# A change to a kernel

A Trainium2 kernel in raw Bass. Each change is traced through the code before it is run; then its result is given, and at the end why.

## The inputs

From the reference program:

~~~python
D_MODEL = 1024
BATCH = 1
SEQ = 1024
DEPTH = 1
DEC_BATCH = 8
DEC_SEQ = 4
PAST_LEN = 8192
PAGE_SIZE = 128
N_META = 16
CONV_CH = D_MODEL // 2
SCONV_K = 3
GDN_HEADS = 4
GDN_DK = 128
GDN_DV = 128
GDN_CONV_K = 4
CHUNK = 64
FFN_HIDDEN = 4 * D_MODEL
EPS = 1e-6
QKV_W = GDN_HEADS * (2 * GDN_DK + GDN_DV)
O_B = 0
O_C = O_B + CONV_CH
O_H = O_C + CONV_CH
O_QKV = O_H + CONV_CH
O_G = O_QKV + QKV_W
O_A = O_G + GDN_HEADS * GDN_DV
O_BETA = O_A + GDN_HEADS
IN_W = O_BETA + GDN_HEADS
MIX_W = CONV_CH + GDN_HEADS * GDN_DV
kernel_name = 'hymba_shortconv_gated_deltanet_step'
_drawn_inputs = setup_inputs
def setup_inputs(seed: int = 0) -> dict:
    key = jax.random.key(seed)
    ks = jax.random.split(key, 20)
    nrm = jax.random.normal
    f32 = jnp.float32
    x_prompt = nrm(ks[0], (BATCH, SEQ, D_MODEL), f32)
    x_sample = nrm(ks[1], (DEC_BATCH, DEC_SEQ, D_MODEL), f32)
    state_conv_a = nrm(ks[2], (DEPTH, DEC_BATCH, SCONV_K - 1, CONV_CH), f32)
    state_conv_qkv = nrm(ks[3], (DEPTH, DEC_BATCH, GDN_CONV_K - 1, QKV_W), f32)
    state_ssm = 0.3 * nrm(ks[4], (DEPTH, DEC_BATCH, GDN_HEADS, GDN_DK, GDN_DV), f32)
    meta_tokens = nrm(ks[5], (N_META, D_MODEL), f32)
    norm_mix = 1.0 + 0.02 * nrm(ks[6], (DEPTH, D_MODEL), f32)
    w_in = nrm(ks[7], (DEPTH, D_MODEL, IN_W), f32) * D_MODEL ** -0.5
    conv_a_w = nrm(ks[8], (DEPTH, SCONV_K, CONV_CH), f32) * SCONV_K ** -0.5
    conv_qkv_w = nrm(ks[9], (DEPTH, GDN_CONV_K, QKV_W), f32) * GDN_CONV_K ** -0.5
    a_log = jnp.log(jax.random.uniform(ks[10], (DEPTH, GDN_HEADS), f32, 1.0, 16.0))
    dt = jnp.exp(jax.random.uniform(ks[11], (DEPTH, GDN_HEADS), f32, np.log(1e-3), np.log(1e-1)))
    dt_bias = dt + jnp.log(-jnp.expm1(-dt))
    gdn_norm = 1.0 + 0.02 * nrm(ks[12], (DEPTH, GDN_DV), f32)
    w_out = nrm(ks[13], (DEPTH, MIX_W, D_MODEL), f32) * MIX_W ** -0.5
    norm_ffn = 1.0 + 0.02 * nrm(ks[14], (DEPTH, D_MODEL), f32)
    w_up = nrm(ks[15], (DEPTH, D_MODEL, FFN_HIDDEN), f32) * D_MODEL ** -0.5
    w_down = nrm(ks[16], (DEPTH, FFN_HIDDEN, D_MODEL), f32) * FFN_HIDDEN ** -0.5
    norm_final = 1.0 + 0.02 * nrm(ks[17], (D_MODEL,), f32)
    return {'x_prompt': x_prompt, 'x_sample': x_sample, 'state_conv_a': state_conv_a,
            'state_conv_qkv': state_conv_qkv, 'state_ssm': state_ssm, 'meta_tokens': meta_tokens,
            'norm_mix': norm_mix, 'w_in': w_in, 'conv_a_w': conv_a_w, 'conv_qkv_w': conv_qkv_w,
            'a_log': a_log, 'dt_bias': dt_bias, 'gdn_norm': gdn_norm, 'w_out': w_out,
            'norm_ffn': norm_ffn, 'w_up': w_up, 'w_down': w_down, 'norm_final': norm_final}
def setup_inputs(seed=0):
    import zlib
    import numpy as np
    out = dict(_drawn_inputs(seed))
    spreads = {}
    factors = {'gdn_norm': 8.0, 'norm_ffn': 3.591, 'norm_final': 2.87}
    for name, (base, spread) in spreads.items():
        noise = np.random.default_rng([zlib.crc32(name.encode()), seed]).standard_normal(out[name].shape)
        drawn = base * np.exp(spread * noise) if base else spread * noise
        out[name] = __import__('jax').numpy.asarray(drawn.astype(out[name].dtype))
    for name, factor in factors.items():
        out[name] = (out[name] * factor).astype(out[name].dtype)
    return out
~~~

## The kernel

This version passes the check below. Parts that the changes do not touch are left out, as marked.

~~~python
from contextlib import ExitStack
import numpy as np
import concourse.bass as bass
from concourse import mybir
ALU = mybir.AluOpType
ACT = mybir.ActivationFunctionType
AX = mybir.AxisListType
F32 = mybir.dt.float32
F32R = mybir.dt.float32r
P = 128
D = 1024
KT = D // P
SEQ, META, NSEQ, LSEQ = 1024, 16, 8, 4
NH = 4
# ... lines 15 to 17 left out
EPS = 1e-6
NS = NSEQ * LSEQ
C0 = NS + META
NT = 1 + SEQ // P
TOK = C0 + SEQ
# ... lines 23 to 28 stand in the diff
O_G = O_QKV + QKVW
O_A = O_G + NH * P
FAR_BELOW = -1e30
SOLVED, SOLVED_SMALL = 32, 16
LEVELS = (5, 6)
# ... lines 34 to 59 left out
def tile_cols(t):
    return (0, C0) if t == 0 else (C0 + (t - 1) * P, P)
def kept_cols(t):
    return (0, NS) if t == 0 else (NS + (t - 1) * P, P)
NG = NH * (NT - 1)
def constants():
    j, i = np.arange(P)[:, None], np.arange(P)[None, :]
    seq = np.where(np.arange(C0) < NS, np.arange(C0) // LSEQ, NSEQ)
    same = seq[:, None] == seq[None, :]
# ... lines 69 to 75 left out
    main[:16, o:o + 2 * NH] = np.tile(np.eye(8), (2, 1))
    row = np.arange(2 * NG)[:, None] % NG
    main[:2 * NG, o + 2 * NH:o + 2 * NH + NT - 1] = np.where(row // NH == np.arange(NT - 1)[None, :], -1, 0)
    main[:2 * NG, o + 2 * NH + NT - 1:] = row % NH == np.arange(NH)[None, :]
# ... lines 80 to 90 left out
def build(nc, x_prompt, x_sample, state_conv_a, state_conv_qkv, state_ssm, meta_tokens, norm_mix, w_in,
# ... lines 92 to 95 left out
    with ctx:
        NY, NSQ = 5, 6
        SLOT = TOK * 4
        R1 = 16512
        RK = R1 + 16 * SLOT
        RYA = RK + 8 * SLOT
# ... lines 102 to 107 left out
        at = {"small": RS}
        def place(name, shape, dt, offset):
            return nc.alloc_sbuf_tensor_at(name, shape, dt, offset=offset)
# ... lines 111 to 118 left out
        def sem(name):
            return ctx.enter_context(nc.semaphore(name))
        ps_pair = [ctx.enter_context(nc.psum_tensor(f"banks{i}", [P, 2, 512], F32)) for i in range(4)]
        ps = [ps_pair[i // 2][:, i % 2, :] for i in range(8)]
        xh = place("xn_high", [P, KT, TOK], F32R, R1)
        xl = place("xn_low", [P, KT, TOK], F32R, R1 + KT * SLOT)
        kf = place("k_feat", [P, NH, TOK], F32, RK)
        vf = place("v_feat", [P, NH, TOK], F32, RK + 16 * SLOT)
        qf = place("q_feat", [P, NH, TOK], F32, RQ)
        ya_h = place("ya_high", [P, NH, TOK], F32R, RYA)
        ya_l = place("ya_low", [P, NH, TOK], F32R, RYA + 4 * SLOT)
        yb_h = place("yb_high", [P, NH, TOK], F32R, RK + 4 * SLOT)
        yb_l = place("yb_low", [P, NH, TOK], F32R, RK)
        hT = place("hT", [P, KT, TOK], F32, RK + 16 * SLOT)
# ... lines 133 to 140 left out
        op_h = [place(f"op_high{i}", [P, 4, HALF], F32R, a) for i, a in enumerate(SLOTS)]
        op_l = [place(f"op_low{i}", [P, 4, HALF], F32R, a + OPB // 2) for i, a in enumerate(SLOTS)]
        op_raw = [place(f"op_raw{i}", [P, 4, HALF], F32, a + OPB // 2) for i, a in enumerate(SLOTS)]
        FIRST_AT = [SLOTS[1 + x // 2] + OPB // 2 * (x % 2) for x in range(NP)]
        op0_h = [place(f"op_first_high{x}", [P, 2, HALF], F32R, a) for x, a in enumerate(FIRST_AT)]
        op0_l = [place(f"op_first_low{x}", [P, 2, HALF], F32R, a + OPB // 4) for x, a in enumerate(FIRST_AT)]
        op0_raw = [place(f"op_first_raw{x}", [P, 2, HALF], F32, a + OPB // 4) for x, a in enumerate(FIRST_AT)]
# ... lines 148 to 153 left out
        x_big = place("x_tok", [P, NT - 1, D], F32, RYA)
        x_small = place("x_tok0", [P, D], F32, RZ)
        square_out = place("square_out", [P, D], F32, RK)
        rows_q = place("rows_q", [28, QKVW], F32, RG)
        rows_a = place("rows_a", [19, CONV], F32, RG + 6144)
        rows_n = place("rows_n", [16, P], F32, RG + 8192)
        ab_raw = place("ab_raw", [P, KT, 8], F32, RG + 3 * SLOT)
# ... lines 161 to 171 stand in the diff
        fold_ab = cm[0:16, 2 * P + 2 * C0:]
        g_picks = place("g_picks", [2 * NG, NT - 1 + NH], F32, RYA + 6 * SLOT + 192)
        tile_pick, head_pick = g_picks[:, 0:NT - 1], g_picks[:, NT - 1:]
        g_pick = place("g_pick", [2 * NG, NT - 1], F32R, RYA + 6 * SLOT + 128)
        g_twice = place("g_twice", [P, 2 * NG], F32, RYA + 6 * SLOT + 256)
        g_high = place("g_high", [2 * NG, P], F32R, RYA + 6 * SLOT + 512)
        g_low = place("g_low", [2 * NG, P], F32R, RYA + 6 * SLOT + 1024)
        g_spread = place("g_spread", [2 * NG, NH * P], F32R, RYA + 7 * SLOT + 1536)
        one = small("one", [P, 1])
# ... lines 181 to 208 left out
        lev = {k: cg[:, P // 2 * i:P // 2 * (i + 1)] for i, k in enumerate(LEVELS)}
# ... lines 210 to 218 left out
        Dm = [place(f"decay{i}", [P, NH * P], F32, RG + a * HB) for i, a in enumerate((0, 1, 4))]
        At_s = [place(f"At_spilled{i}", [P, NH * P], F32, RG + (2 + i) * HB) for i in range(2)]
        gate = [place(f"gate_row{i}", [P, TOK], F32, RG + i * SLOT) for i in range(2)]
        vn = place("vn", [P, NH * P], F32, RG + 2 * SLOT)
        pb = {k: place(f"pairs{k}", [P, NH * P], F32, RG + 2 * SLOT + (2 + i) * HB) for i, k in enumerate(LEVELS)}
        ahead_small = place("ahead_small", [P, C0], F32, RG + 2 * SLOT + 4 * HB)
        assert 4 * HB + 4 * C0 <= 2 * SLOT
        qk0 = place("qk0", [C0, NH * C0], F32, RG + 2 * SLOT + HB)
        RV = RK + 16 * SLOT
# ... lines 228 to 252 left out
        gate_d = scratch("gate_kept_rows", [NH, P, TOK])
        op_d = [scratch(f"ops_kept{b}", [NP, P, n, HALF]) for b, (_, n) in enumerate(BLOCKS)]
# ... lines 255 to 257 left out
        hsq = place("h_squares", [P, TOK], F32, RZ + XS)
        ROW = KEPT * 4
        up_at = (RING, FREE + XS)
        w_up_raw = [place(f"w_up_raw{i}", [P, KT, 2 * P], F32, a) for i, a in enumerate(up_at)]
        s_at = (FREE, FREE + XS + 8192)
        w_up_sum = [place(f"w_up_sum{i}", [P, 4, P], F32, a) for i, a in enumerate(s_at)]
# ... lines 264 to 271 left out
        assert 2 * OPB + 32768 <= 16 * SLOT and s_at[1] + 2048 <= R1
        u_buf = [place(f"u_rows{i}", [P, 2, KEPT], F32, RK + 3 * OPB + 2 * ROW * i) for i in range(2)]
        assert 3 * OPB + 4 * ROW <= 16 * SLOT
# ... lines 275 to 279 left out
        wx_raw = [place(f"w_last_raw{i}", [P, LT, 2 * P], F32, a) for i, a in enumerate(wx_at)]
        wx_l = [place(f"w_last_low{i}", [P, LT, 2 * P], F32R, a) for i, a in enumerate(wx_at)]
# ... lines 282 to 288 left out
        FIN = [t for g in LAST_GROUPS for t in GTILES[g] if t] + [0]
# ... lines 290 to 303 left out
        w_load = [sem("w_load0"), sem("w_load1")]
        w_high = sem("w_high"); w_low = sem("w_low"); acc_done = sem("acc_done")
        acc_read_act = sem("acc_read_act"); acc_read_dve = sem("acc_read_dve")
        z_hist = sem("z_hist"); conv_done = sem("conv_done"); silu_done = sem("silu_done")
        last_cols = sem("last_cols"); last_turned = sem("last_turned"); last_kept = sem("last_kept")
# ... lines 309 to 315 stand in the diff
        g_rows = sem("g_rows"); g_diff = sem("g_diff"); d_exp = sem("d_exp"); kk_made = sem("kk_made"); kk_kept = sem("kk_kept")
        spill_sent = [sem(f"spill_sent{i}") for i in range(5)]; at_sent = [sem("at_sent0"), sem("at_sent1")]
        gathered = sem("gathered"); gathered0 = sem("gathered0"); inverse_set = sem("inverse_set")
        solved = sem("solved"); solved_turned = sem("solved_turned"); solved0 = sem("solved0")
# ... lines 320 to 357 left out
        U_UNIT = {cx: u for u, cx in enumerate(U_SEQ)}
        D_UNIT = {bxp: len(U_SEQ) + u for u, bxp in enumerate(D_SEQ)}
        LAST0 = len(U_SEQ) + len(D_SEQ)
        U_SET = {cx: i for i, cx in enumerate(U_SETS)}
        D_SET = {bxp: len(U_SETS) + i for i, bxp in enumerate(D_SEQ)}
# ... lines 363 to 365 left out
        def unit_tables():
            pairs, reads = [], []
            for u, (c, x) in enumerate(U_SEQ):
# ... lines 369 to 523 left out
        def _(sp):
# ... lines 525 to 553 left out
            def slice_x(f):
# ... lines 555 to 560 left out
                cols, dst = slice(P * f, P * f + P), (xs0, xs)[f % 2]
                sp.dma_start(dst[0:NS, 0, :], xs_v[:, cols]).then_inc(x_slice[f % 2], 16)
                sp.dma_start(dst[:, 1:NT, :], xp_v[:, :, cols]).then_inc(x_slice[f % 2], 16)
# ... lines 564 to 581 left out
            def step(u):
# ... lines 583 to 608 left out
                if u == TILE0["k"]:
                    sp.wait_ge(norms_mid, 2)
# ... lines 611 to 690 left out
            def load_first_op(x):
# ... lines 692 to 694 left out
                sp.dma_start(op0_raw[x][:, :, :], op_d[0][KEPT_OPS.index(PRODUCTS[x][1])]).then_inc(op_load[x // 2 % 2], 16)
# ... lines 696 to 705 left out
            def load_part(b, m):
                k0, n = BLOCKS[b]
                dst = ((w_down_12, w_down_22) if b else (w_first_12, w_first_22))[m]
                sp.wait_ge(w_load[1], (A12_LOADED, A22_LOADED)[m][b] - 16 * n)
                for j in range(n):
                    sp.dma_start(dst[:, j, :, :], w_down_part_v[m, :, k0 + j, :, :]).then_inc(w_load[1], 16)
# ... lines 712 to 781 left out
        def _(pool):
# ... lines 783 to 790 left out
            def split_low(n):
# ... lines 792 to 794 left out
                pool.tensor_tensor(w_l[n % 2][:, :, :], w_raw[n % 2][:, :, :], w_h[n % 2][:, :, :].bitcast(F32),
                                   ALU.subtract).then_inc(w_low, 1)
            for t in range(NT):
                x_power(t)
                if t == 3:
                    pool.wait_ge(ab_hi, 1)
                    pool.tensor_tensor(ab_w[:, :, 8:16], ab_raw[:, :, :], ab_w[:, :, 0:8].bitcast(F32),
                                       ALU.subtract).then_inc(ab_lo, 1)
# ... lines 803 to 851 left out
            def beside():
                pool.wait_ge(norms_mid, 2)
                pool.wait_ge(silu_done, 2 * NH)
                pool.tensor_copy(wq[:, :, :, LSEQ:2 * LSEQ], qf[:, :, 0:NS].rearrange("p h (b r) -> p h b r", r=LSEQ))
                pool.memset(wsT[:, :, NS:C0], 0.0)
                pool.memset(qsT[:, :, NS:C0], 0.0).then_inc(q_beside, 1)
            def decay_states(h):
                pool.wait_ge(sample_made, 1)
# ... lines 860 to 868 stand in the diff
                    history(n)
                if n == 0:
                    pool.wait_ge(x_low, 3 * KT)
                    pick_column()
# ... lines 873 to 897 left out
            def up_sum(c):
                pool.wait_ge(w_load[c % 2], W_UP[c])
                pool.tensor_tensor(up_source(c, "S1"), up_part(c, "A21"), up_part(c, "A22"), ALU.add).then_inc(s_made, 1)
            def up_less_own(c):
                pool.wait_ge(s_made, S_MADE["up", c, "S1"])
                pool.tensor_tensor(up_source(c, "S2"), up_source(c, "S1"), up_part(c, "A11"), ALU.subtract).then_inc(s_made, 1)
            def up_difference(c):
                pool.wait_ge(s_made, S_MADE["up", c, "S1"])
                pool.tensor_tensor(up_part(c, "S3"), up_part(c, "A11"), up_part(c, "A21"), ALU.subtract).then_inc(s_made, 1)
            def up_rest(c):
                pool.wait_ge(s_made, S_MADE["up", c, "S2"])
                pool.tensor_tensor(up_part(c, "S4"), up_part(c, "A12"), up_source(c, "S2"), ALU.subtract).then_inc(s_made, 1)
            def up_low(c, x):
# ... lines 911 to 913 left out
                pool.tensor_tensor(set_l[s % 4][:, :, :], up_source_at(s), set_h[s % 4][:, :, :].bitcast(F32),
                                   ALU.subtract).then_inc(w_low, 1)
            def turned_low(name, j):
                pool.wait_ge(high_s, UP_HIGHS[name][j])
                pool.wait_ge(turned_s, 13 + j)
                pool.tensor_tensor(up_l[name][:, j, :], up_raw[name][:, j, :], up_h[name][:, j, :].bitcast(F32),
                                   ALU.subtract).then_inc(turned_low_s, 1)
# ... lines 921 to 954 left out
            def down_sum(b, pair):
                pool.wait_ge(w_load[0], HALF_LOADED[b])
                pool.wait_ge(w_load[1], A22_LOADED[b])
                pool.tensor_tensor(down_source(b, pair, "S1"), down_source(b, pair, "A21"), down_source(b, pair, "A22"),
                                   ALU.add).then_inc(s_made, 1)
            def down_difference(b, pair):
                pool.wait_ge(s_made, S_MADE[b, pair, "S1"])
                pool.tensor_tensor(down_source(b, pair, "S3"), down_source(b, pair, "A11"), down_source(b, pair, "A21"),
                                   ALU.subtract).then_inc(s_made, 1)
            def down_less_own(b, pair):
                pool.wait_ge(s_made, S_MADE[b, pair, "S1"])
                pool.tensor_tensor(down_source(b, pair, "S2"), down_source(b, pair, "S1"), down_source(b, pair, "A11"),
                                   ALU.subtract).then_inc(s_made, 1)
            def down_rest(b, pair):
                pool.wait_ge(s_made, S_MADE[b, pair, "S2"])
                pool.wait_ge(w_load[1], A12_LOADED[b])
                pool.tensor_tensor(down_source(b, pair, "S4"), down_source(b, pair, "A12"), down_source(b, pair, "S2"),
                                   ALU.subtract).then_inc(s_made, 1)
            def down_low(b, x, pair):
# ... lines 974 to 976 left out
                pool.tensor_tensor(down_set(b, set_l, s), down_source(b, pair, PRODUCTS[x][0]),
                                   down_set(b, set_h, s).bitcast(F32), ALU.subtract).then_inc(w_low, 1)
# ... lines 979 to 1001 left out
            for pair in range(PAIRS):
                pool.wait_ge(w_high, set_made(LAST_SET + pair))
                pool.tensor_tensor(wx_l[pair][:, :, :], wx_raw[pair][:, :, :], wx_h[pair][:, :, :].bitcast(F32),
                                   ALU.subtract).then_inc(w_low, 1)
# ... lines 1006 to 1010 left out
        def _(act):
# ... lines 1012 to 1014 left out
            def split_high(n):
# ... lines 1016 to 1018 left out
                act.activation(w_h[n % 2][:, :, :], w_raw[n % 2][:, :, :], ACT.Copy).then_inc(w_high, 1)
# ... lines 1020 to 1025 left out
            def keep_ab(g):
                c0, w = GROUPS[g]
                act.wait_ge(ab_made, g + 1)
                act.activation(abT[:, c0:c0 + w], ps[7 - g % 2][0:16, 0:w], ACT.Copy).then_inc(ab_kept, 1)
            for t in GTILES[0]:
# ... lines 1031 to 1033 left out
            for m in range(3 * KT):
                g, k = m // KT, m % KT
                c0, w = GROUPS[g]
                act.wait_ge(x_turned, m + 1)
                act.activation(xh[:, k, c0:c0 + w], ps[turn_bank(g, k)][:, 0:w], ACT.Copy,
                               scale=tn[:, k:k + 1]).then_inc(x_high, 1)
                if m == 3:
                    act.wait_ge(s_ahead, 16)
                    act.activation(ab_w[:, :, 0:8], ab_raw[:, :, :], ACT.Copy).then_inc(ab_hi, 1)
# ... lines 1043 to 1056 left out
            def g_exps():
# ... lines 1058 to 1063 left out
                act.activation(sc["egn"][:, :, :], sc["eg"][:, :, :], ACT.Copy, scale=-1.0).then_inc(g_exp, 1)
            def silu(n):
                kind, i, _ = IN_TILES[n]
                dst = {"k": kf, "q": qf, "v": vf}[kind][:, i, :]
                act.wait_ge(conv_done, n + 1)
                act.activation(dst, dst, ACT.Silu).then_inc(silu_done, 1)
            def square(j):
# ... lines 1071 to 1082 stand in the diff
                act.activation(n[:, :, :], n[:, :, :], ACT.Sqrt).then_inc(norms_root, 1)
            def evict(n, g):
                kind, i, _ = IN_TILES[n]
                c0, w = GROUPS[g]
                bank = in_bank(n, g)
                if kind in ("k", "q", "v"):
                    zb = z[n % 2]
                    dst = {"k": kf, "q": qf, "v": vf}[kind][:, i, :]
# ... lines 1091 to 1102 left out
                    if g == 0:
                        act.activation(zb[:, 0:56].rearrange("p (b r) -> p b r", r=7)[:, :, 3:7],
                                       bank[:, 0:NS].rearrange("p (b r) -> p b r", r=LSEQ), ACT.Copy)
                        act.activation(zb[:, 59:59 + w - NS], bank[:, NS:w], ACT.Copy)
                    else:
                        act.activation(zb[:, 59 + c0 - NS:59 + c0 - NS + w], bank[:, 0:w], ACT.Copy)
                    act.activation(dst[:, c0:c0 + w], bank[:, 0:w], ACT.Copy, scale=now).then_inc(acc_read_act, 1)
# ... lines 1110 to 1119 left out
                if kind == "C":
# ... lines 1121 to 1126 left out
                    act.activation(z[0][:, c0:c0 + w], bank[:, 0:w], ACT.Copy).then_inc(acc_read_act, 1)
            def conv_high(n, g):
# ... lines 1129 to 1133 left out
                act.activation(ya_h[:, i, c0:c0 + w], z[1][:, c0:c0 + w], ACT.Copy).then_inc(ya_high_s, 1)
# ... lines 1135 to 1188 left out
            def yb_high(t):
                c0, c = kept_cols(t)
                act.wait_ge(yb_full_s, t + 1)
                act.activation(yb_h[:, :, c0:c0 + c], ybt[:, :, 0:c], ACT.Copy).then_inc(yb_high_s, 1)
# ... lines 1193 to 1255 left out
            def keep_slice(f, g):
# ... lines 1257 to 1261 left out
                act.activation(hT[:, hrow(f), c0:c0 + w], ps[6 + m % 2][:, 0:w], ACT.Copy).then_inc(x_slice_kept, 1)
# ... lines 1263 to 1277 left out
            def turned_high(name, j):
                act.wait_ge(turned_s, 4 * ("T1", "T3", "T2", "T4").index(name) + j + 1)
                act.activation(up_h[name][:, j, :], up_raw[name][:, j, :], ACT.Copy).then_inc(high_s, 1)
            def up_set_high(c, x):
# ... lines 1282 to 1286 left out
                act.activation(set_h[s % 4][:, :, :], up_source(c, name), ACT.Copy).then_inc(w_high, 1)
# ... lines 1288 to 1353 left out
            def down_set_high(b, x, pair):
# ... lines 1355 to 1364 left out
                act.activation(down_set(b, set_h, s), down_source(b, pair, name), ACT.Copy).then_inc(w_high, 1)
            def first_op_high(x):
                act.wait_ge(op_load[x // 2 % 2], FIRST_LOADS[x // 2])
                act.activation(op0_h[x][:, :, :], op0_raw[x][:, :, :], ACT.Copy).then_inc(high_s, 1)
            def op_high(o):
                i = op_slot(o)
                act.wait_ge(op_load[o % 2], op_loads(o))
                act.activation(op_h[i][:, :, :], op_raw[i][:, :, :], ACT.Copy).then_inc(high_s, 1)
            def last_u_high(i):
                act.wait_ge(acc_done, done(D_UNIT[1, 0, PAIRS - 1]))
                act.activation(u_h[:, i, :], u_buf[i // 2][:, i % 2, :], ACT.Copy).then_inc(u_squared, 1)
# ... lines 1376 to 1403 left out
            for pair in range(PAIRS):
                act.activation(wx_h[pair][:, :, :], wx_raw[pair][:, :, :], ACT.Copy).then_inc(w_high, 1)
# ... lines 1406 to 1432 left out
        def _(pe):
# ... lines 1434 to 1445 left out
            pe.transpose(ps[0][:, 0:16], rows_n[:, :], eye[0:16, 0:16]).then_inc(rows_turned, 1)
# ... lines 1447 to 1472 left out
            def made_ab(g):
                w0, w = GROUPS[g]
# ... lines 1475 to 1478 left out
                for k in range(KT):
                    pe.matmul(ps[7 - g % 2][0:16, 0:w], ab_w[:, k, 0:16], xh[:, k, w0:w0 + w], start=(k == 0), stop=False)
                for k in range(KT):
                    ins = pe.matmul(ps[7 - g % 2][0:16, 0:w], ab_w[:, k, 0:16], xl[:, k, w0:w0 + w], start=False,
# ... lines 1483 to 1500 left out
            for f in range(QKVW // P):
                ins = pe.transpose(ps[3][:, 28 * f:28 * f + 28], rows_q[:, P * f:P * f + P], eye[0:28, 0:28])
            for f in range(CONV // P):
                ins = pe.transpose(ps[4][:, 19 * f:19 * f + 19], rows_a[:, P * f:P * f + P], eye[0:19, 0:19])
# ... lines 1505 to 1507 left out
            def turn_last(n, bank):
# ... lines 1509 to 1513 left out
                pe.transpose(ps[bank][0:r, 0:P], last_in[m % 2][:, 0:r], eye).then_inc(last_turned, 1)
            def turn_ab():
                pe.wait_ge(ab_kept, 3)
                for t in range(NT):
                    o, c = tile_cols(t)
                    ins = pe.matmul(ps[5][0:c, 8 * t:8 * t + 8], abT[:, o:o + c], fold_ab, start=True, stop=True)
                ins.then_inc(ab_turned, 1)
            def sum_g():
# ... lines 1522 to 1525 left out
                pe.matmul(ps[5][0:C0, 32:36], upper_s, small_g, start=True, stop=True)
                pe.matmul(ps[5][:, 64:96], one[:, 0:1].to_broadcast([P, P]), big, start=True, stop=True)
                pe.matmul(ps[5][0:C0, 96:100], same_s, small_g, start=True, stop=True)
                pe.matmul(ps[5][:, 128:160], one[0:C0, 0:1].to_broadcast([C0, P]), g_seq[0:C0, :, :],
# ... lines 1530 to 1555 stand in the diff
                if t:
                    pe.wait_ge(g_diff, t)
                else:
                    pe.wait_ge(g_ready, 2)
                if t:
                    if t == 1:
                        pe.wait_ge(g_kept, 8)
                    for h in range(0, NH, 2):
                        hs = slice(P * h, P * h + 2 * P)
# ... lines 1565 to 1572 left out
            def turn_g():
                pe.wait_ge(g_kept, 6)
                pe.transpose(ps[5][0:2 * NG, 256:256 + P], g_twice[:, :], eye).then_inc(g_summed, 1)
            def products_kk(t):
                o, c = tile_cols(t)
# ... lines 1578 to 1585 left out
            def products_qk(t, bank):
                o, c = tile_cols(t)
# ... lines 1588 to 1590 left out
            def turn_k(t, bank):
                o, c = tile_cols(t)
                for h in range(NH):
                    ins = pe.transpose(ps[bank][0:c, P * h:P * h + P], kf[:, h, o:o + c], eye)
# ... lines 1595 to 1600 left out
            def state_of_k(t):
                o, c = tile_cols(t)
                pe.wait_ge(xy_kept, len(LEVELS) * t)
                pe.wait_ge(s_kept, t)
                for h in range(NH):
                    hs = slice(P * h, P * h + P)
                    ins = pe.matmul(ps[L_BANK][:, hs], kf[:, h, o:o + c], S[:, hs], start=True, stop=True)
                ins.then_inc(w_made, 1)
            def level_p(t, k):
                m = len(LEVELS) * (t - 1) + LEVELS.index(k)
# ... lines 1611 to 1847 left out
            for g in range(2):
                bank_free(0, g)
                pe.wait_ge(yb_low_s, GTILES[g][-1] + 1)
# ... lines 1851 to 1988 left out
        def _(dve):
# ... lines 1990 to 1994 left out
            def mean_x(t):
                dve.wait_ge(x_sq, t + 1)
                dve.tensor_scalar(ssx[0:rows(t), t:t + 1], ssx[0:rows(t), t:t + 1], 1.0 / D, EPS, ALU.mult,
                                  ALU.add).then_inc(x_ms, 1)
# ... lines 1999 to 2011 left out
            dve.tensor_tensor(w_l[0][:, :, :], w_raw[0][:, :, :], w_h[0][:, :, :].bitcast(F32),
                              ALU.subtract).then_inc(w_low, 1)
            for m in range(3 * KT):
# ... lines 2015 to 2017 left out
                dve.scalar_tensor_tensor(out=xl[:, k, c0:c0 + w], in0=ps[turn_bank(g, k)][:, 0:w], scalar=tn[:, k:k + 1],
                                         in1=xh[:, k, c0:c0 + w].bitcast(F32), op0=ALU.mult,
                                         op1=ALU.subtract).then_inc(x_low, 1)
# ... lines 2021 to 2060 left out
            def ab_first():
# ... lines 2062 to 2066 left out
                link(dve.tensor_tensor(sc["g"][:, :, :], ab[:, :, 0:NH], dtb[:, :].unsqueeze(1).to_broadcast([P, NT, NH]), ALU.add))
                link(dve.tensor_scalar(sc["eg"][:, :, :], sc["g"][:, :, :], -1.0, None, ALU.mult))
                dve.tensor_tensor(sc["eg"][:, :, :], sc["eg"][:, :, :], sc["g"][:, :, :], ALU.max).then_inc(ab_tok, 1)
            def ab_second():
                dve.wait_ge(ab_act, 4)
                link(dve.tensor_scalar(sc["g"][:, :, :], sc["g"][:, :, :], 0.0, None, ALU.max))
                link(dve.tensor_tensor(sc["g"][:, :, :], sc["g"][:, :, :], sc["tmp"][:, :, :], ALU.add))
                link(dve.tensor_tensor(sc["g"][:, :, :], sc["g"][:, :, :], al[:, :].unsqueeze(1).to_broadcast([P, NT, NH]), ALU.mult))
                link(dve.tensor_scalar(sc["g"][:, :, :], sc["g"][:, :, :], -1.0, None, ALU.mult))
                link(dve.tensor_scalar(sc["beta"][:, :, :], sc["beta"][:, :, :], 1.0, None, ALU.add))
# ... lines 2077 to 2080 left out
            def g_keep():
# ... lines 2082 to 2088 left out
                dve.tensor_tensor(sc["egl"][:, 1:NT, :], g3(ps[5][:, 64:96]), sc["gneg"][:, 1:NT, :],
                                  ALU.add).then_inc(g_kept, 1)
                dve.tensor_tensor(sc["egl"][0:C0, 0, :], ps[5][0:C0, 96:100], sc["gneg"][0:C0, 0, :],
                                  ALU.add).then_inc(g_kept, 1)
# ... lines 2093 to 2099 left out
            def spread_g():
                dve.wait_ge(g_summed, 2)
                dve.wait_ge(s_ahead, 64)
                turned = ps[5][0:2 * NG, 256:256 + P]
                dve.tensor_copy(g_pick[:, :], tile_pick)
                link(dve.tensor_copy(g_high[:, :], turned))
                link(dve.tensor_tensor(g_low[:, :], turned, g_high[:, :].bitcast(F32), ALU.subtract))
                for i, part in enumerate((g_high, g_low)):
                    r = slice(NG * i, NG * i + NG)
                    dve.tensor_tensor(h3(g_spread[r, :]), part[r, :].bitcast(F32).unsqueeze(1).to_broadcast([NG, NH, P]),
# ... lines 2110 to 2138 stand in the diff
                link(dve.reciprocal(rk[:, :, :], nk[:, :, :]))
                dve.tensor_tensor(sc["kd_s"][:, :, :], rk[:, :, :], sc["egl"][:, :, :], ALU.mult)
                link(dve.tensor_tensor(c_[:, :, :], rk[:, :, :], sc["beta"][:, :, :], ALU.mult))
                dve.tensor_tensor(p_[:, :, :], c_[:, :, :], rk[:, :, :], ALU.mult).then_inc(norms_done, 1)
                dve.wait_ge(norms_done, 1)
# ... lines 2144 to 2148 left out
            def conv_tap(n, j):
                kind, i, _ = IN_TILES[n]
                f = {"q": 0, "k": NH, "v": 2 * NH}[kind] + i
                dst = {"k": kf, "q": qf, "v": vf}[kind][:, i, :]
# ... lines 2153 to 2155 left out
                tap(z[n % 2], 3, 7, 56, tq[:, f, 24:28], j, 3, dst, begun=True)
# ... lines 2157 to 2161 left out
            def evict_h(n, g):
                i = IN_TILES[n][1]
                c0, w = GROUPS[g]
# ... lines 2165 to 2180 left out
            def evict_b(n, g):
                i = IN_TILES[n][1]
                c0, w = GROUPS[g]
# ... lines 2184 to 2195 left out
            def conv_low(n):
# ... lines 2197 to 2200 left out
                dve.tensor_tensor(ya_l[:, i, 0:KEPT], z[1][:, 0:KEPT], ya_h[:, i, 0:KEPT].bitcast(F32),
                                  ALU.subtract).then_inc(ya_low_s, 1)
# ... lines 2203 to 2228 left out
            def solve_step(tb, inv, tmp, size, j):
                n, m = size - 1 - j, j + 1
                col = tb[:, size * j + j + 1:size * j + size]
                row = inv[:, size * j:size * j + m]
# ... lines 2233 to 2289 left out
            def keep_p(t, k):
# ... lines 2291 to 2296 left out
                dst = pb[k][:, :].rearrange("p (h n two b) -> p h n two b", h=NH, two=2, b=b)[:, :, :, 0, :]
                mask = lev[k].rearrange("p (n b) -> p n b", b=b).unsqueeze(1).to_broadcast([P, NH, P // 2 // b, b])
                dve.tensor_tensor(dst, src, mask, ALU.mult).then_inc(p_kept, 1)
            def keep_xy(t, k):
# ... lines 2301 to 2307 left out
                dve.tensor_tensor(ys, ys, second(made, b), ALU.subtract).then_inc(xy_kept, 1)
# ... lines 2309 to 2328 left out
            def keep_o(t):
# ... lines 2330 to 2334 left out
                dve.tensor_tensor(ob[0:c, :], ps[O_BANK][0:c, :], t1[0:c, :], ALU.add).then_inc(o_kept, 1)
            def norm_o(t):
                c = rows(t)
                dve.wait_ge(o_sq, t + 1)
                dve.tensor_scalar(sc["tmp"][0:c, t, :], sc["sso"][0:c, t, :], 1.0 / P, EPS, ALU.mult,
                                  ALU.add).then_inc(o_ms, 1)
# ... lines 2341 to 2346 left out
            def split_o(t):
                k0, kc = kept_cols(t)
                dve.wait_ge(yb_high_s, t + 1)
                dve.tensor_tensor(yb_l[:, :, k0:k0 + kc], ybt[:, :, 0:kc], yb_h[:, :, k0:k0 + kc].bitcast(F32),
                                  ALU.subtract).then_inc(yb_low_s, 1)
# ... lines 2352 to 2371 left out
            def keep_sample_states(h):
                dve.wait_ge(ss_made, h + 1)
                dve.wait_ge(ss_decayed, h + 1)
                for half, bank in enumerate((O_BANK, S_BANK)):
                    sh = SSs[h // 2][:, h % 2, 4 * half:4 * half + 4, :]
                    dve.tensor_tensor(sh, sh, ps[bank][:, :].rearrange("p (b e) -> p b e", b=4), ALU.add).then_inc(ss_kept, 1)
# ... lines 2378 to 2441 left out
            def split_low(n):
                dve.wait_ge(w_high, n + 1)
                dve.wait_ge(acc_done, 3 * (n - 1))
                dve.tensor_tensor(w_l[n % 2][:, :, :], w_raw[n % 2][:, :, :], w_h[n % 2][:, :, :].bitcast(F32),
                                  ALU.subtract).then_inc(w_low, 1)
            for n in range(N_IN):
                kind, i, _ = IN_TILES[n]
                for g in range(3):
# ... lines 2450 to 2460 left out
                    if u == 7:
                        ab_second()
                    if u == 9:
                        g_keep()
# ... lines 2465 to 2472 stand in the diff
                        keep_norms(0 if u == 17 else 1)
                    if ROWS_AT <= u < ROWS_AT + NT:
                        decay_diff(u - ROWS_AT)
                    if u == 18:
# ... lines 2477 to 2481 left out
                    if u in SMALL_SOLVE:
                        small_solve(SMALL_SOLVE.index(u))
# ... lines 2484 to 2505 left out
            def out_rows(f, g):
# ... lines 2507 to 2512 left out
                dve.tensor_tensor(hc, hc, out_bank(n, g)[:, 0:w], ALU.add).then_inc(acc_read_dve, 1)
# ... lines 2514 to 2517 left out
                else:
                    square = ps[6 + m % 2][:, 0:w]
                    link(dve.tensor_tensor(square, hc, hc, ALU.mult))
                    dve.tensor_tensor(hs_, hs_, square, ALU.add).then_inc(h_sq, 1)
# ... lines 2522 to 2525 left out
            def half_low(name, f, half, count):
                dve.wait_ge(high_s, count)
                dve.scalar_tensor_tensor(out=up_l[name][:, f % 4, :], in0=h_half(f, half), scalar=gain(f),
                                         in1=up_h[name][:, f % 4, :].bitcast(F32), op0=ALU.mult,
                                         op1=ALU.subtract).then_inc(low_s, 1)
            def difference(f):
                dve.tensor_tensor(up_raw["T1"][:, f, :], h_half(f, 0), h_half(f, 1), ALU.subtract).then_inc(turned_s, 1)
            def difference_low(f):
                dve.wait_ge(high_s, 2 * f + 2)
                dve.scalar_tensor_tensor(out=up_l["T1"][:, f, :], in0=up_raw["T1"][:, f, :], scalar=gain(f),
                                         in1=up_h["T1"][:, f, :].bitcast(F32), op0=ALU.mult,
                                         op1=ALU.subtract).then_inc(low_s, 1)
# ... lines 2538 to 2551 left out
            def turned_raw(name, j):
                if name == "T3":
                    dve.wait_ge(high_s, 17 + j)
                    dve.scalar_tensor_tensor(out=up_raw["T3"][:, j, :], in0=h_half(j, 1), scalar=gain(j),
                                             in1=up_raw["T3"][:, j, :], op0=ALU.mult,
                                             op1=ALU.subtract).then_inc(turned_s, 1)
                elif name == "T2":
                    dve.wait_ge(turned_s, 5 + j)
                    dve.scalar_tensor_tensor(out=up_raw["T2"][:, j, :], in0=h_half(j, 0), scalar=gain(j),
                                             in1=up_raw["T3"][:, j, :], op0=ALU.mult,
                                             op1=ALU.subtract).then_inc(turned_s, 1)
                else:
                    dve.wait_ge(turned_s, 9 + j)
                    dve.scalar_tensor_tensor(out=up_raw["T4"][:, j, :], in0=h_half(4 + j, 0), scalar=gain(4 + j),
                                             in1=up_raw["T2"][:, j, :], op0=ALU.mult,
                                             op1=ALU.subtract).then_inc(turned_s, 1)
            def turned_low(name, j):
                dve.wait_ge(high_s, UP_HIGHS[name][j])
                dve.tensor_tensor(up_l[name][:, j, :], up_raw[name][:, j, :], up_h[name][:, j, :].bitcast(F32),
                                  ALU.subtract).then_inc(low_s, 1)
            def mean_h(g):
                c0, w = KEPT_GROUPS[g]
                dve.wait_ge(h_sum, g + 1)
                dve.tensor_scalar(hsq[:, c0:c0 + w], ps[6 + g % 2][:, 0:w], 1.0 / D, EPS, ALU.mult,
                                  ALU.add).then_inc(rstd_mid, 1)
# ... lines 2577 to 2621 left out
            def whole_rows(i):
                u, row = U_UNIT[0, i], i // 4
# ... lines 2624 to 2645 left out
            def turn_u12(c):
                dve.wait_ge(u_squared, 2 * c + 2)
                dve.tensor_tensor(u_half(c, 0, 1), u_half(c, 0, 0), u_half(c, 0, 1), ALU.subtract).then_inc(turned_s, 1)
# ... lines 2649 to 2651 left out
                dve.tensor_tensor(t_tmp["T2"][:, :], u_half(c, 1, 1), u_half(c, 0, 1), ALU.add).then_inc(turned_s, 1)
            def turn_u34(c):
                dve.wait_ge(turned_s, 16 + 4 * c + 2)
                dve.tensor_tensor(t_tmp["T3"][:, :], u_half(c, 0, 0), t_tmp["T2"][:, :], ALU.subtract).then_inc(turned_s, 1)
                dve.tensor_tensor(t_tmp["T4"][:, :], u_half(c, 1, 0), t_tmp["T2"][:, :], ALU.subtract).then_inc(turned_s, 1)
# ... lines 2657 to 2661 left out
            def down_rows(b, x, pair):
# ... lines 2663 to 2665 left out
                for mi, half, sign in (SINGLE_READS[x] if b else (CHAIN_READS[x],)):
                    hc = split(quarter(pair, mi, half))
                    dve.wait_ge(acc_read_dve, read(u - 1))
                    dve.tensor_tensor(hc, hc, both, ALU.add if sign > 0 else ALU.subtract).then_inc(acc_read_dve, 1)
            def first_op_low(x):
                dve.wait_ge(high_s, FIRST_HIGH + x + 1)
                dve.tensor_tensor(op0_l[x][:, :, :], op0_raw[x][:, :, :], op0_h[x][:, :, :].bitcast(F32),
                                  ALU.subtract).then_inc(low_s, 1)
            def op_low(o, part):
                i, rows_ = op_slot(o), slice(2 * part, 2 * part + 2)
                dve.wait_ge(high_s, FIRST_HIGH + NP + o + 1)
                dve.tensor_tensor(op_l[i][:, rows_, :], op_raw[i][:, rows_, :], op_h[i][:, rows_, :].bitcast(F32),
                                  ALU.subtract).then_inc(low_s, 1)
            def last_u_low(i):
                dve.wait_ge(u_squared, 2 * UP_PAIRS + i + 1)
                dve.tensor_tensor(u_l[:, i, :], u_buf[i // 2][:, i % 2, :], u_h[:, i, :].bitcast(F32), ALU.subtract).then_inc(u_scaled, 1)
# ... lines 2682 to 2775 left out
            def last_rows(q):
# ... lines 2777 to 2783 left out
                dve.tensor_tensor(hc, hc, unit_bank(u)[:, 0:w], ALU.add).then_inc(acc_read_dve, 1)
            def mean_square(r):
# ... lines 2786 to 2789 left out
                dve.tensor_scalar(ssx[0:c, t:t + 1], ssx[0:c, t:t + 1], 1.0 / D, EPS, ALU.mult, ALU.add).then_inc(x_ms, 1)
# ... lines 2791 to 2843 left out
~~~

## The check

Each version is built for the chip and then run in the instruction-level simulator with its race detector on. The run must end, and the outputs must be finite and agree with the reference within bounds. A version can fail by a data race, a semaphore race, a deadlock, NaN or inf, wrong values, a read of memory that it has not written, or a refusal by the build. The simulator fills memory that was never written with NaN and refuses most reads of bytes that still belong to an earlier tile.

## Change 1, to the kernel above

~~~diff
--- before.py
+++ after.py
@@ -23,6 +23,9 @@
 PRM = TOK - NS
 GROUPS = [(0, C0 + 2 * P), (C0 + 2 * P, 3 * P), (C0 + 5 * P, 3 * P)]
 GTILES = [(0, 1, 2), (3, 4, 5), (6, 7, 8)]
+QUAD = 32
+QUARTERS = [(0, C0 + 2 * P), (C0 + 2 * P, 2 * P), (C0 + 4 * P, 2 * P), (C0 + 6 * P, 2 * P)]
+QTILES = [(0, 1, 2), (3, 4), (5, 6), (7, 8)]
 KEPT = NS + SEQ
 KEPT_GROUPS = [(0, NS + 2 * P), (NS + 2 * P, 3 * P), (NS + 5 * P, 3 * P)]
 O_B, O_C, O_H, O_QKV = 0, CONV, 2 * CONV, 3 * CONV
@@ -161,11 +164,8 @@
         ab_w = place("ab_w", [P, KT, 16], F32R, RG + 3 * SLOT + 256)
         abT = place("abT", [16, TOK], F32, RK + 4 * SLOT)
         sq = [place(f"squares{i}", [P, TOK], F32, RYA + i * SLOT) for i in range(2)]
-        sq_h = [place(f"squares_high{i}", [P, TOK], F32R, RYA + (2 + i) * SLOT) for i in range(2)]
-        sq_l = [place(f"squares_low{i}", [P, TOK], F32R, RYA + (4 + i) * SLOT) for i in range(2)]
-        NROW = 3 * NH
-        pick = place("pick", [P, 2 * NROW], F32R, RYA + 6 * SLOT)
-        ssr = place("ss_rows", [NROW, 3 * P], F32, RYA + 7 * SLOT)
+        pick = place("pick", [P, 2 * QUAD], F32, RYA + 2 * SLOT)
+        ssr = place("ss_rows", [P, QUARTERS[0][1]], F32, RYA + 3 * SLOT)
         cm = small("c_main", [P, 2 * P + 2 * C0 + 2 * NH])
         eye, upper = cm[:, 0:P], cm[:, P:2 * P]
         upper_s, same_s = cm[0:C0, 2 * P:2 * P + C0], cm[0:C0, 2 * P + C0:2 * P + 2 * C0]
@@ -309,7 +309,7 @@
         last_sent = [sem("last_sent0"), sem("last_sent1")]
         ya_high_s = sem("ya_high_s")
         ya_low_s = sem("ya_low_s")
-        sq_full = sem("sq_full"); sq_high = sem("sq_high"); sq_low = sem("sq_low"); pick_set = sem("pick_set")
+        sq_full = sem("sq_full"); pick_set = sem("pick_set")
         ss_rows = sem("ss_rows"); ss_turned = sem("ss_turned"); ss_done = sem("ss_done")
         norms_mid = sem("norms_mid"); norms_root = sem("norms_root"); norms_done = sem("norms_done")
         s_levels = sem("s_levels"); s_ahead = sem("s_ahead"); s_states = sem("s_states")
@@ -860,9 +860,10 @@
                 sh = SSs[h // 2][:, h % 2, :, :]
                 pool.tensor_tensor(sh, sh, eg_seq[:, :, h:h + 1].to_broadcast([P, NSEQ, P]), ALU.mult).then_inc(ss_decayed, 1)
             def pick_column():
-                pool.memset(pick[:, :].bitcast(F32), 0.0).then_inc(pick_set, 1)
-                pool.wait_ge(pick_set, 1)
-                pool.memset(pick[:, NROW:NROW + 1].bitcast(F32), 1.0).then_inc(pick_set, 1)
+                pool.memset(pick[:, :], 0.0).then_inc(pick_set, 1)
+                pool.memset(ssr[:, :], 0.0).then_inc(pick_set, 1)
+                pool.wait_ge(pick_set, 2)
+                pool.memset(pick[:, QUAD:QUAD + 1], 1.0).then_inc(pick_set, 1)
             for n in range(N_IN):
                 kind, i, _ = IN_TILES[n]
                 if kind in ("k", "q", "v"):
@@ -1071,12 +1072,8 @@
                 src = (kf if j < NH else qf)[:, j % NH, :]
                 act.wait_ge(silu_done, j + 1)
                 if j >= 2:
-                    act.wait_ge(sq_low, j - 1)
+                    act.wait_ge(ss_done, j - 1)
                 act.activation(sq[j % 2][:, :], src, ACT.Square).then_inc(sq_full, 1)
-                act.wait_ge(sq_full, j + 1)
-                if j >= 2:
-                    act.wait_ge(ss_done, j - 1)
-                act.activation(sq_h[j % 2][:, :], sq[j % 2][:, :], ACT.Copy).then_inc(sq_high, 1)
             def norm_roots(i):
                 n = sc[("nk", "rq_s")[i]]
                 act.wait_ge(norms_mid, i + 1)
@@ -1530,26 +1527,23 @@
                           start=True, stop=True).then_inc(g_summed, 1)
             def sum_squares(j):
                 if j == 0:
-                    pe.wait_ge(pick_set, 2)
+                    pe.wait_ge(pick_set, 3)
                 if j == NH:
                     pe.wait_ge(norms_mid, 1)
-                pe.wait_ge(sq_low, j + 1)
+                pe.wait_ge(sq_full, j + 1)
                 i = j % NH
-                for m, g in enumerate((1, 0, 2)):
-                    c0, w = GROUPS[g]
-                    row = NH * g + i
-                    for part in (sq_h, sq_l):
-                        ins = pe.matmul(ps[7][0:NROW, 0:w], pick[:, NROW - row:2 * NROW - row], part[j % 2][:, c0:c0 + w],
-                                        start=(i == 0 and m == 0 and part is sq_h),
-                                        stop=(i == NH - 1 and m == 2 and part is sq_l))
+                for a, (c0, w) in enumerate(QUARTERS):
+                    ins = pe.matmul(ps[7][QUAD * a:QUAD * a + QUAD, 0:w], pick[:, QUAD - i:2 * QUAD - i],
+                                    sq[j % 2][:, c0:c0 + w], start=(i == 0), stop=(i == NH - 1))
                 ins.then_inc(ss_done, 1)
             def turn_squares(i):
                 pe.wait_ge(ss_rows, i + 1)
-                for t in range(NT):
-                    o, c = tile_cols(t)
-                    g = [t in x for x in GTILES].index(True)
-                    o -= GROUPS[g][0]
-                    ins = pe.transpose(ps[7][0:c, NROW * t:NROW * t + NROW], ssr[:, o:o + c], eye[0:NROW, 0:NROW])
+                for a, ts in enumerate(QTILES):
+                    for t in ts:
+                        o, c = tile_cols(t)
+                        o -= QUARTERS[a][0]
+                        ins = pe.matmul(ps[7][0:c, NH * t:NH * t + NH], ssr[:, o:o + c], eye[:, QUAD * a:QUAD * a + NH],
+                                        start=True, stop=True)
                 ins.then_inc(ss_turned, 1)
             def decay_rows(t):
                 c = rows(t)
@@ -2110,29 +2104,19 @@
                                       head_pick[r, :].unsqueeze(2).to_broadcast([NG, NH, P]), ALU.mult)\
                        .then_inc(g_kept, 1)
             nk, rk, c_, p_ = sc["nk"], sc["rk"], sc["c"], sc["p"]
-            def square_low(j):
-                dve.wait_ge(sq_high, j + 1)
-                if j >= 2:
-                    dve.wait_ge(ss_done, j - 1)
-                dve.tensor_tensor(sq_l[j % 2][:, :], sq[j % 2][:, :], sq_h[j % 2][:, :].bitcast(F32),
-                                  ALU.subtract).then_inc(sq_low, 1)
             def keep_rows(i):
                 dve.wait_ge(ss_done, NH * (i + 1))
                 dve.wait_ge(ss_turned, i)
-                dve.tensor_copy(ssr[:, :], ps[7][0:NROW, 0:3 * P]).then_inc(ss_rows, 1)
+                w0, w = QUARTERS[0][1], QUARTERS[1][1]
+                dve.tensor_copy(ssr[0:QUAD, w:w0], ps[7][0:QUAD, w:w0])
+                dve.tensor_copy(ssr[:, 0:w], ps[7][:, 0:w]).then_inc(ss_rows, 1)
             def keep_norms(i):
                 dst = (nk, sc["rq_s"])[i]
                 dve.wait_ge(ss_turned, i + 1)
                 link(dve.memset(dst[:, 0, :], 1.0))
-                for g, ts in enumerate(GTILES):
-                    turned = ps[7][:, 0:NROW * NT].rearrange("p (t r) -> p t r", r=NROW)
-                    r0 = NH * g
-                    if g == 0:
-                        dve.tensor_scalar(dst[0:C0, 0, :], turned[0:C0, 0, r0:r0 + NH], EPS, None, ALU.add)
-                        ts = ts[1:]
-                    ins = dve.tensor_scalar(dst[:, ts[0]:ts[-1] + 1, :], turned[:, ts[0]:ts[-1] + 1, r0:r0 + NH],
-                                            EPS, None, ALU.add)
-                ins.then_inc(norms_mid, 1)
+                turned = ps[7][:, 0:NH * NT].rearrange("p (t h) -> p t h", h=NH)
+                dve.tensor_scalar(dst[0:C0, 0, :], turned[0:C0, 0, :], EPS, None, ALU.add)
+                dve.tensor_scalar(dst[:, 1:NT, :], turned[:, 1:NT, :], EPS, None, ALU.add).then_inc(norms_mid, 1)
             def scale_norms_k():
                 dve.wait_ge(norms_root, 1)
                 dve.wait_ge(g_exp, 4)
@@ -2465,8 +2449,6 @@
                         double_g()
                     if u == 12:
                         spread_g()
-                    if u % 3 == 0 and 6 <= u < 6 + 6 * NH:
-                        square_low((u - 6) // 3)
                     if u in (16, 28):
                         keep_rows(0 if u == 16 else 1)
                     if u in (17, 29):
~~~

### Trace

1. Hunks in order.
   - Constants: `QUAD = 32`, `QUARTERS`, `QTILES`.
   - Buffers: `sq_h`, `sq_l` and `NROW` go. `pick` becomes F32 [128, 64] at RYA+2·SLOT, and `ssr` becomes F32 [128, 304] at RYA+3·SLOT.
   - Semaphores: `sq_high` and `sq_low` go.
   - Pool `pick_column`: an extra memset of `ssr`, so `pick_set` ends at 3.
   - ACT `square`: the copy goes and the wait becomes `ss_done`.
   - PE `sum_squares`: four fp32 matmuls into four quadrants of `ps[7]`. `turn_squares`: nine matmuls against columns of `eye`.
   - DVE: `square_low` goes, `keep_rows` makes two copies, and `keep_norms` reads 36 columns.
   - The DVE unit loop loses its `square_low` call.

2. Constants. C0 = 32+16 = 48 and TOK = 1072. `QUARTERS` is (0,304), (304,256), (560,256), (816,256), and the last ends at 1072. Tile 0 is (0,48), tile 1 (48,128), tile 2 (176,128), ending at 304. Tile 3 starts at 304, tile 5 at 560, tile 7 at 816, and tile 8 ends at 1072. The tables agree.

3. Placement. SLOT = 4288 bytes. `pick` takes 256 bytes of slot 2 and `ssr` 1216 bytes of slot 3. `sq` has slots 0 and 1, and the printed `g_*` buffers are in slots 6 and 7. The earlier tenant is `x_big`, 32768 bytes from RYA. Could x still be read when Pool clears? Pool runs `pool.wait_ge(x_low, 3 * KT)` first. The last `x_low` follows the last turn of x out of `x_big`, by way of the PSUM bank it reads. The old bytes are therefore dead.

4. Later tenants. `ya_h` rows 2 and 3 cover `pick` and `ssr`. Is the last PE read of `ssr` finished by then? DVE calls `keep_norms(1)` at u = 29, which waits `ss_turned` 2. The B/C/H tiles come after the twelve q/k/v tiles, at u = 36 or later. `ya_h` is written by `conv_high` from `z[1]`; its waits are in left-out lines 1129 to 1133. On the printed order, DVE's part in those tiles follows u = 29. The `wq` write waits `norms_mid` 2, and so does SP at `TILE0["k"]`. No printed writer enters slots 2 or 3 early.

5. `pick_column`. Memset of `pick` gives 1, memset of `ssr` gives 2, in some order of completion. `pool.wait_ge(pick_set, 2)` needs both, so the value cannot be met by one alone. The one-column write then gives 3, and PE waits 3. The Trainium skill's GPSIMD page warns that consecutive Pool instructions are no barrier; here the overlapping pair has the wait and the unwaited pair is disjoint.

6. ACT. j = 0 and 1 write `sq[0]` and `sq[1]` with no reuse wait. j = 2 waits `ss_done` 1, the PE read of j = 0; j = 7 waits `ss_done` 6, the read of j = 5. Could the moved wait close a cycle? The same wait already stood in the same function, one instruction later. Only the link through DVE is gone. `ss_done` 5 needs `norms_mid` 1, which needs squares 0 to 3 only. No cycle follows.

7. PE products. Window `pick[:, 32-i:64-i]` has its one at index 32, which is output row i. For i = 0 it is columns 32..63, and for i = 3 it is 29..60; both are inside 64. Quarter a lands on partitions 32a..32a+31, with row 32a+i holding the sum and the other rows receiving zeros. Widths 304 and 256 fit a bank. Four accumulation groups are open in one bank with four `start=True`; does one clear another? The Trainium skill's PSUM page says clearing is per bank × written quadrant and that groups in different quadrants are independent. M is exactly 32 and each group starts at 0, 32, 64 or 96, so none touches its neighbour.

8. Operand legality. `pick` and `sq` are both F32, as in the existing products of `upper_s` and `small_g`. K is 128 from partition 0. The column tiles at 32, 64 and 96 are the new form; the Trainium skill's TensorE page lists 0/32/64/96 as positions and says the output start chooses the column tile. Whether the builder derives 96 by itself is not visible in printed lines. ACT writes `sq` and PE waits `sq_full` j+1, reaching 8 at j = 7. The increment sits on the fourth matmul, and matmuls complete in program order.

9. `ps[7]` before the first product. `made_ab` used `ps[7]` for g = 0 and 2, and ACT reads partitions 0..15 there. `turn_ab` waits `ab_kept` 3. Its PE position before `sum_squares(0)` is in a left-out line; the former rows 0..11 overlapped the same ACT read, so the needed order is unaltered. The quadrants above 0 are new targets, but no printed user reads them at that time.

10. `keep_rows`. After `ss_done` 4, w0 = 304 and w = 256. The first copy moves partitions 0..31, columns 256..303, all written by quarter 0. The second moves all 128 partitions, columns 0..255, written by all four groups with M = 32. Nothing unwritten is read. Is the first copy finished when the second's `ss_rows` arrives? VectorE is strict FIFO, and the DVE page says the next op does not start until the pipe empties, so the later completion covers the earlier write. Neither copy reads the other's bytes.

11. `turn_squares`. It contracts all 128 partitions of `ssr`. Tile 2 reads columns 176..303, and partitions 32..127 at 256..303 hold the zeros of Pool's memset, never overwritten. That memset precedes `pick_set` 3, hence `ss_done`, hence `keep_rows`. For a = 3, t = 8: o = 944−816 = 128, columns 128..255, and `eye[:, 96:100]` picks rows 96..99. Output [128,4] goes to columns 32..35. For t = 0 the output is [48,4] at 0..3. Unpicked rows are finite zeros or finite sums, so no NaN enters. Each group opens and closes alone.

12. `keep_norms`. The view 0:36 splits as 9 by 4. Tile 0 reads partitions 0..47, the rest all 128 for t = 1..8; each was written. The memset of 1.0 is linked ahead of the tile 0 write. The two scalings are disjoint, and the later one increments `norms_mid`, once per call as before.

13. Second round. `sum_squares(4)` waits `norms_mid` 1, so DVE has left bank 7 before `start=True`. `keep_rows(1)` waits `ss_done` 8 and `ss_turned` 1, so PE has left `ssr`. The corner of zeros remains. `sum_squares(7)` writes row 32a+3 and the closing counts are 8, 2 and 2. The `sq_full` counts reach 8 and have no printed reader except PE.

14. Values. The window places head i at row i for k and q, and `dst[:, t, h]` receives the same sum plus EPS as before. Fp32 operands replace the high/low pair, with no loss of accuracy.

15. Weighing. No certain fault was found. The riskiest new access is the full-height read of `ssr` for tile 2; `pool.memset(ssr[:, :], 0.0)` together with `pe.wait_ge(pick_set, 3)` closes it. The residual doubts are the builder's handling of an output at partition 96 and the unseen waits before slots 2 and 3 are reused. The forecast is a pass.

Verdict before the run: it passes the check (chance of passing: 86 in 100).

### Result

The version passed the check. It also gave the right result on a Trainium2 chip.

## Why change 1 passed

A near version failed with a data race:

~~~text
PsumBankConflict: PSUM bank conflict (core 0): PE WRITE(banks3) and the earlier PE WRITE(banks3) both use PSUM bank 7, partitions 0-31, and nothing orders them: the earlier instruction is PE instruction #610 and engine PE is only synchronized with PE instructions through #583. PSUM collision: two Tensor Engine matmuls from different row tiles (stationary operands at SBUF partitions 0 and 32, tiling mode 32x128) write the same PSUM bank quadrant (partitions 0-127 and 0-127) without ordering. The PE array runs different row tiles of one tiling mode concurrently; on trn2 this is NRT error 1004 (PSUM_COLLISION) at 4 or more fp32 columns per matmul and silently wrong sums at 1-2 columns.
[cut]
~~~

From that version to this one:

~~~diff
--- before.py
+++ after.py
@@ -862,5 +862,6 @@
             def pick_column():
                 pool.memset(pick[:, :], 0.0).then_inc(pick_set, 1)
-                pool.wait_ge(pick_set, 1)
+                pool.memset(ssr[:, :], 0.0).then_inc(pick_set, 1)
+                pool.wait_ge(pick_set, 2)
                 pool.memset(pick[:, QUAD:QUAD + 1], 1.0).then_inc(pick_set, 1)
             for n in range(N_IN):
@@ -1527,5 +1528,5 @@
             def sum_squares(j):
                 if j == 0:
-                    pe.wait_ge(pick_set, 2)
+                    pe.wait_ge(pick_set, 3)
                 if j == NH:
                     pe.wait_ge(norms_mid, 1)
@@ -1539,9 +1540,9 @@
                 pe.wait_ge(ss_rows, i + 1)
                 for a, ts in enumerate(QTILES):
-                    r = slice(QUAD * a, QUAD * a + NH)
                     for t in ts:
                         o, c = tile_cols(t)
                         o -= QUARTERS[a][0]
-                        ins = pe.transpose(ps[7][0:c, NH * t:NH * t + NH], ssr[r, o:o + c], eye[r, r])
+                        ins = pe.matmul(ps[7][0:c, NH * t:NH * t + NH], ssr[:, o:o + c], eye[:, QUAD * a:QUAD * a + NH],
+                                        start=True, stop=True)
                 ins.then_inc(ss_turned, 1)
             def decay_rows(t):
~~~

The likeliest break was `turn_squares`: nine products write bank 7 with nothing between them. Here each takes `ssr[:, o:o + c]` and `eye[:, QUAD * a:QUAD * a + NH]`. Both start at partition 0 with K = 128, so all share one row tile, and the quarter is chosen by identity columns.

The near version took `ssr[r, o:o + c]` and `eye[r, r]` with `r` starting at 0, 32, 64 and 96. Its message names stationary operands at partitions 0 and 32, mode 32x128, writing one bank quadrant unordered. That fits a = 0 against a = 1; the exact pair of loop trips is likely. The message and the Trainium skill's PSUM page give the same rule: different row tiles of one tiling mode must not write one PSUM bank quadrant without ordering. Disjoint output columns do not help.

Full contraction also reads rows and columns that `keep_rows` never writes: partitions 32..127, columns 256..303, met at t = 2. `pool.memset(ssr[:, :], 0.0)` makes them zero, and `pool.wait_ge(pick_set, 2)` with `pe.wait_ge(pick_set, 3)` orders that. Leaving the memset out is not run.

The four `sum_squares` outputs differ in column tile only, which the PSUM page allows in one bank on disjoint partitions.

The trace in hindsight. Step 11 decided the data side: the unwritten corner is zero. No step asked about row tiles in `turn_squares`, the hazard the near version met; step 11 states the 128-partition contraction without drawing that conclusion.

Step 10 is false in "the next op does not start until the pipe empties": the Vector page adds that an op that is not held starts earlier, and denies that DRAIN is a visibility fence. Both copies start in quadrant 0, so that argument does not carry the ordering.

Step 6 is false in "one instruction later": the activation and the `sq_full` wait both stood between.

Steps 3, 4 and 9 rested partly on left-out lines; 4 also guessed the tile order. The pass settles the output at partition 96 and, for the simulator, the reuse doubts.

To carry over. When several small PE products or transposes with operands at different start partitions write one PSUM bank, check their row tiles as well as their output columns. If full-height contraction replaces them, check that every added row is written and finite.
